# A change to a kernel

A Trainium2 kernel in raw Bass. Each change is traced through the code before it is run; then its result is given, and at the end why.

## The inputs

From the reference program:

~~~python
D_MODEL = 1024
BATCH = 1
SEQ = 1024
DEPTH = 1
CONV_WIDTH = D_MODEL
CONV_K = 3
N_Q_HEADS = 16
N_KV_HEADS = 4
HEAD_DIM = 64
ATTN_WIDTH = N_Q_HEADS * HEAD_DIM
KV_WIDTH = N_KV_HEADS * HEAD_DIM
WINDOW = 128
BLOCK = 128
N_BRANCHES = 2
EPS = 1e-6
NEG_INF = -1e30
IN_SIZES = (CONV_WIDTH, CONV_WIDTH, CONV_WIDTH, CONV_WIDTH,
            ATTN_WIDTH, KV_WIDTH, KV_WIDTH, ATTN_WIDTH,
            N_BRANCHES * D_MODEL)
IN_COLS = sum(IN_SIZES)
SPLIT_POINTS = tuple(int(c) for c in np.cumsum(IN_SIZES)[:-1])
N_MEM = 256
MIX_WIDTH = D_MODEL
POOL_WIDTH = MIX_WIDTH // 2
POOL_GROUPS = 4
POOL_GROUP_DIM = POOL_WIDTH // POOL_GROUPS
POOL_WINDOWS = (2, 4, 8, 16)
GLA_VALUE_WIDTH = MIX_WIDTH - POOL_WIDTH
GLA_KEY_WIDTH = GLA_VALUE_WIDTH // 2
GLA_HEADS = 4
GLA_DK = GLA_KEY_WIDTH // GLA_HEADS
GLA_DV = GLA_VALUE_WIDTH // GLA_HEADS
GLA_GATE_RANK = 16
GLA_GATE_NORMALIZER = 16.0
GLA_CHUNK = 64
OFF_Q = POOL_WIDTH
OFF_K = OFF_Q + GLA_KEY_WIDTH
XATTN_HEADS = 4
def setup_inputs(seed=0):
    out = dict(first_inputs(seed))
    for name, value in second_inputs(seed + 1).items():
        if name != "x":
            out[name + "_2"] = value
    return out
def setup_inputs(seed=0):
    import zlib
    import numpy as np
    out = dict(_drawn_inputs(seed))
    spreads = {}
    factors = {'q_norm_g': 8.0,
     'k_norm_g': 8.0,
     'sinks': 25.643,
     'gate_b': 8.0,
     'gk_b_2': 3.309,
     'gla_norm_w_2': 3.01,
     'norm_xattn_w_2': 8.0,
     'norm_mem_w_2': 7.201,
     'ffn_conv_b_2': 46.766,
     'norm_ffn_w_2': 8.0}
    for name, (base, spread) in spreads.items():
        noise = np.random.default_rng([zlib.crc32(name.encode()), seed]).standard_normal(out[name].shape)
        drawn = base * np.exp(spread * noise) if base else spread * noise
        out[name] = __import__('jax').numpy.asarray(drawn.astype(out[name].dtype))
    for name, factor in factors.items():
        out[name] = (out[name] * factor).astype(out[name].dtype)
    return out
~~~

## The kernel

This version passes the check below. Parts that the changes do not touch are left out, as marked.

~~~python
from contextlib import ExitStack
import concourse.bass as bass
from concourse import mybir
F32 = mybir.dt.float32
F32R = mybir.dt.float32r
U32 = mybir.dt.uint32
ALU = mybir.AluOpType
ACT = mybir.ActivationFunctionType
AX_X = mybir.AxisListType.X
P = 128
D = 1024
S = 1024
KT = D // P
HALF = 512
NB = S // P
EPS = 1e-6
NEG = -1e30
V_C, B_C, C_C, Z_C, Q_C, K_C, V_A, Z_A, G_A, G_B = 0, 8, 16, 24, 32, 40, 42, 44, 52, 60
HEADS, KV, DH = 16, 4, 64
MEM = 256
POOL_WINDOWS = (2, 4, 8, 16)
CHUNK = 64
XHEADS, XD = 4, 256
FF = 2816
FF_TILES = FF // P
# ... lines 26 to 35 stand in the diff
T_QK = T_GL + 1
T_V = T_QK + 4
T_R = T_V + 4
T_WO2 = T_R + 4
T_XQ = T_WO2 + 8
T_MK = T_XQ + 8
T_MV = T_MK + 8
# ... lines 43 to 48 left out
PCOL, _at = {}, 0
for _name, _n in PARAM_ROWS:
    PCOL[_name] = _at
# ... lines 52 to 55 left out
PCOLS = FFW2 + 2 * 2 * FF_TILES
class Tally:
    def __init__(self, eng, sem):
        self.eng, self.sem, self.base, self.n, self.i, self.per = eng, sem, 0, 0, None, 0
# ... lines 60 to 62 left out
    def add(self, ins):
        self.n += 1
        ins.then_inc(self.sem, 1)
    def link(self, ins):
        self.add(ins)
        self.eng.wait_ge(self.sem, self.value())
    def enter(self, i, per, start=0):
        self.base += self.n - start * per
        self.n, self.i, self.per = 0, i, per
    def leave(self, end):
        assert self.n == self.per, (self.n, self.per)
        self.base += self.per * end
        self.n, self.i = 0, None
def hybrid_then_mixer_kernel(nc, x, norm_g, w_in, conv_w, q_norm_g, k_norm_g, sinks, w_conv_out, w_attn_out,
# ... lines 77 to 81 left out
    with ctx:
        def sem(name):
            return ctx.enter_context(nc.semaphore(name))
        BIG = KT * S * 4
# ... lines 86 to 89 left out
        A, B, C, DD, E = (base0 + n * BIG for n in range(5))
        WRING = base0 + 5 * BIG
        def at(name, shape, dtype, offset):
            size = 4
            for n in shape[1:]:
                size *= n
            assert offset + size <= end0, (name, offset + size - end0)
            return nc.alloc_sbuf_tensor_at(name, shape, dtype, offset=offset)
# ... lines 98 to 109 left out
        R = keep("R", [P, S], F32)
# ... lines 111 to 116 left out
        half_sel = keep("half_sel", [P, 2], F32)
        pcol = keep("pcol", [P, PCOLS], F32)
# ... lines 119 to 126 left out
        rq = keep("rq", [P, NB, 2, 4, 2], F32)
# ... lines 128 to 133 left out
        TMP = top[0]
        sq = [at(f"sq{n}", [P, S], F32, TMP + n * 4 * S) for n in range(2)]
        ssum = at("ssum", [P, S], F32, TMP + 8 * S)
        rows = at("rows", [P, 3, P], F32, TMP + 12 * S)
# ... lines 138 to 143 stand in the diff
        xraw = at("xraw", [P, NB, D], F32, C)
        xt32 = at("xt32", [P, KT, S], F32, DD)
        q32 = at("q32", [P, 2, 4, S], F32, C)
        sqq = at("sqq", [P, 2, 4, S], F32, E)
        kT32 = at("kT32", [P, 2, P + S], F32, DD)
        v32 = at("v32", [P, NB + 1, 2 * P], F32, DD + 9216)
# ... lines 150 to 155 left out
        qhi = at("qhi", [P, 2, 4 * P], F32R, E)
        qlo = at("qlo", [P, 2, 4 * P], F32R, E + 4096)
        Sx = [at(f"Sx{n}", [P, 4, 2 * P], F32, E + 8192 + 4096 * n) for n in range(2)]
        pthi = at("pthi", [P, 2, 4 * P], F32R, E + 16384)
# ... lines 160 to 165 stand in the diff
        resid = at("resid", [P, KT, S], F32, DD)
        x2hi = at("x2hi", [P, KT, S], F32R, E)
        x2lo = at("x2lo", [P, KT, S], F32R, C)
        qk32 = at("qk32", [P, 4, S], F32, A)
# ... lines 170 to 222 left out
        bank = [ctx.enter_context(nc.psum_tensor(f"bank{n}", [P, 2, HALF], F32)) for n in range(4)]
        def ps(n):
            return bank[n // 2][:, n % 2, :]
# ... lines 226 to 231 left out
        s_acc = sem("acc_ready")
        s_free = sem("acc_free")
# ... lines 234 to 255 left out
        s_qms = sem("q_mean_square")
        s_qrs = sem("q_root")
        s_vt = sem("v_transposed")
# ... lines 259 to 271 left out
        s_o = sem("o_ready")
        s_od = sem("o_copied")
        s_zt = sem("z_tanh")
        s_zof = sem("z_gated")
        s_zhi = sem("z_hi")
        s_zlo = sem("z_lo")
# ... lines 278 to 283 stand in the diff
        s_mhi = sem("merged_hi")
        s_mlo = sem("merged_lo")
        s_ft = sem("out_transposed")
        s_fc = sem("out_copied")
# ... lines 288 to 339 left out
        s_ffn_tanh = sem("ffn_tanh")
        s_ffn_prod = sem("ffn_prod")
        s_ffn_hi = sem("ffn_hi")
        s_ffn_lo = sem("ffn_lo")
# ... lines 344 to 355 stand in the diff
            holds[0] = (holds[0] + 1) % 8
            if eng.engine == nc.scalar.engine:
                eng.activation(idle_act[:, holds[0]:holds[0] + 1], eps[:, :], ACT.Copy)
            else:
                eng.tensor_copy(idle_dve[:, holds[0]:holds[0] + 1], eps[:, :])
        @block.sync
        def _(sp):
            def load(t, slot, src):
# ... lines 364 to 366 left out
                sp.dma_start(wraw[slot][:, 0:k, :], src).then_inc(s_w[slot], 16)
            def loads(t0, n, *srcs):
                m = len(srcs)
                with sp.Fori(0, n // m) as i:
                    for j, (w, c, step) in enumerate(srcs):
                        load(m * i + (t0 + j), (t0 + j) % 2, w[:, :, bass.ds(i * step + c, 1), :]
                             .rearrange("p k t n -> p k (t n)"))
            n_par = [0]
            def par(dst, src):
                sp.dma_start(dst, src).then_inc(s_par, 16)
# ... lines 377 to 397 left out
            for t, c in ((0, K_C), (1, K_C + 1), (2, V_A), (3, V_A + 1)):
                load(t, t % 2, w1[:, :, c, :])
                if t == 1:
                    for f in range(KT):
# ... lines 402 to 410 stand in the diff
            win2 = w_in_2[0]
            w2p = tiles(win2[:, 0:4 * P])
            w2q = tiles(win2[:, 4 * P:8 * P])
# ... lines 414 to 440 left out
            for n in range(2):
                sp.wait_ge(s_store[n], 16 * NB // 2)
        @block.gpsimd
        def _(pool):
# ... lines 445 to 463 left out
            def sum_squares(n, f, buf):
# ... lines 465 to 469 left out
                else:
                    pool.wait_ge(s_sum, f + 8 * n)
                    pool.tensor_tensor(ssum[:, :], ssum[:, :], sq[buf][:, :], ALU.add).then_inc(s_sum, 1)
# ... lines 473 to 477 left out
            pool.wait_ge(s_sf, KV)
            late_built = Tally(pool, s_late)
            late_built.link(pool.memset(cmask[:, :], 1.0))
            late_built.link(pool.affine_select(out=cmask[:, :], in_=cmask[:, :], compare_op=ALU.is_ge, fill=0.0,
                                               base=0, pattern=[[1, P]], channel_multiplier=-1))
            late_built.link(pool.memset(cmask[0:CHUNK, CHUNK:P], 0.0))
# ... lines 484 to 489 stand in the diff
                    pool.wait_ge(s_back, 16 * n)
                pool.dma_start(resid[:, 2 * n:2 * n + 2, :], spill_v[:, 2 * n:2 * n + 2, :]).then_inc(s_back, 16)
            for f in range(KT):
# ... lines 493 to 495 left out
            pool.wait_ge(s_acc, 2 * T_P)
# ... lines 497 to 499 left out
            pool.wait_ge(s_acc, 2 * T_XQ)
            pool.dma_start(mraw[:, :, :], mem_2[0].rearrange("(b p) d -> p b d", p=P)).then_inc(s_mem_loaded, 16)
            for f in range(KT):
                sum_squares(3, f, f % 2)
            pool.wait_ge(s_acc, 2 * (T_END - KT))
            pool.dma_start(gfin[:, :], norm_final_w_2.rearrange("(a d) -> a d", a=1).broadcast_to([P, D]))\
# ... lines 506 to 517 stand in the diff
                        xh, xl = hi[:, k, h * HALF:(h + 1) * HALF], lo[:, k, h * HALF:(h + 1) * HALF]
                        pe.matmul(acc, whi[slot][:, k, :], xh, start=(k == 0), stop=False)
                        pe.matmul(acc, whi[slot][:, k, :], xl, start=False, stop=False)
                        last = pe.matmul(acc, wlo[slot][:, k, :], xh, start=False, stop=(k == k_tiles - 1))
                    last.then_inc(s_acc, 1)
# ... lines 523 to 561 left out
            pe.wait_ge(s_free, 2 * T_Q)
            for c in range(4):
                for n in range(4):
                    b, f = 2 * c + n // 2, n % 2
# ... lines 566 to 577 stand in the diff
            def scores(b, g):
                gg, q = g // 2, 64 * (g % 2)
                pe.wait_ge(s_plo, 2 * b + (gg + 1))
                if not isinstance(b, int) or 4 * b + g > 0:
                    pe.wait_ge(s_sf, 4 * b + g)
                for hh in range(4):
                    o = ps(4 + hh // 2)[:, (hh % 2) * 2 * P:(hh % 2 + 1) * 2 * P]
                    qh, ql = (w[q:q + 64, gg, hh * P:(hh + 1) * P] for w in (qhi, qlo))
                    kh, kl = (w[q:q + 64, gg, :] for w in (khi, klo))
                    pe.matmul(o, qh, kh, start=True, stop=False)
                    pe.matmul(o, qh, kl, start=False, stop=False)
                    last = pe.matmul(o, ql, kh, start=False, stop=True)
                last.then_inc(s_s, 1)
# ... lines 591 to 599 left out
            def weigh(u, b, g, first=False):
# ... lines 601 to 607 left out
                    pe.matmul(ps(0), vh, ptlo[:, kb, :], start=False, stop=False)
                    last = pe.matmul(ps(0), vl, pthi[:, kb, :], start=False, stop=(kb == 1))
                last.then_inc(s_o, 1)
# ... lines 611 to 621 stand in the diff
            last_u = 4 * NB
            turn(last_u - 2, 0)
            weigh(last_u - 3, NB - 1, 1)
            turn(last_u - 1, 1)
# ... lines 626 to 631 stand in the diff
            with pe.Fori(0, 8) as i:
# ... lines 633 to 645 stand in the diff
            dense(T_P, T_P % 2, x2hi, x2lo, ready=(s_xlo, 8, 1))
            mean_square(1)
            for t in range(T_P + 1, T_QK):
                dense(t, t % 2, x2hi, x2lo)
# ... lines 650 to 707 left out
            def gla_out(b):
# ... lines 709 to 712 left out
                for h in range(4):
# ... lines 714 to 716 left out
                    for c in range(2):
                        lo = m * P + c * CHUNK
# ... lines 719 to 756 left out
            with pe.Fori(0, 4) as i:
                for j in range(2):
                    t, slot = 2 * i + (T_MK + j), (T_MK + j) % 2
                    pe.wait_ge(s_wlo, t + 1)
                    pe.wait_ge(s_free, 2 * t - 2)
                    acc = ps(2 * slot)[:, 0:MEM]
# ... lines 763 to 767 left out
            with pe.Fori(0, 4) as i:
                for j in range(2):
                    t, slot = 2 * i + (T_MV + j), (T_MV + j) % 2
                    pe.wait_ge(s_wlo, t + 1)
                    pe.wait_ge(s_free, 2 * t - 2)
                    for a in range(2):
                        acc = ps(2 * slot)[:, a * P:(a + 1) * P]
# ... lines 775 to 833 left out
            last_u = 4 * XHEADS
# ... lines 835 to 844 left out
            for n in FF_GROUPS:
# ... lines 846 to 855 left out
                with pe.Fori(0, 4) as i:
                    for j in range(2):
                        dense(2 * i + (t + j), (t + j) % 2, fhi, flo, k_tiles=n,
                              ready=(s_ffn_lo, 2 * (done - n), 2))
# ... lines 860 to 871 left out
        def _(act):
            order = Tally(act, s_act)
            def split(t, slot):
                if isinstance(t, int):
                    act.wait_ge(s_w[slot], 16 * (t // 2 + 1))
                else:
                    raise AssertionError("use split_at")
                if t >= 2:
                    act.wait_ge(s_acc, 2 * (t - 1))
                act.activation(whi[slot][:, :, :], wraw[slot][:, :, :], ACT.Copy).then_inc(s_whi, 1)
            def split_at(i, m, t0):
                slot = t0 % 2
                act.wait_ge(s_w[slot], i * (8 * m) + 16 * (t0 // 2 + 1))
                act.wait_ge(s_acc, i * (2 * m) + 2 * (t0 - 1))
                act.activation(whi[slot][:, :, :], wraw[slot][:, :, :], ACT.Copy).then_inc(s_whi, 1)
            def prepare(n, f, buf, src, hi, g):
                act.activation(hi[:, f, :], src[:, f, :], ACT.Copy, scale=pcol[:, g:g + 1]
                               if isinstance(g, int) else pcol[:, bass.ds(g, 1)]).then_inc(s_xhi, 1)
# ... lines 890 to 898 left out
            act.activation(pcol[:, :], ps(7)[:, 0:PCOLS], ACT.Copy).then_inc(s_pcol, 1)
            act.wait_ge(s_pcol, 1)
            for f in range(KT):
                for h in range(2):
                    n = 2 * f + h
                    act.wait_ge(s_xt, n + 1)
                    act.activation(xt32[:, f, h * HALF:(h + 1) * HALF], ps(4 + n % 4), ACT.Copy).then_inc(s_xc, 1)
# ... lines 906 to 917 left out
            for n in range(4):
                act.wait_ge(s_kms, n + 1)
                act.activation(rk[:, n // 2, (n % 2) * HALF:(n % 2 + 1) * HALF], ps(4 + n), ACT.Sqrt,
                               bias=eps[:, 0:1], scale=1.0 / DH).then_inc(s_krs, 1)
            with act.Fori(0, 2) as i:
                for jj in range(4):
# ... lines 924 to 926 left out
                    act.activation(sqq[q:q + 64, bass.ds(i, 1), 2 * j:2 * j + 2, :],
                                   q32[q:q + 64, bass.ds(i, 1), 2 * j:2 * j + 2, :], ACT.Square).then_inc(s_qsq, 1)
            act.wait_ge(s_pad, 2)
            for c in range(4):
                act.wait_ge(s_vt, c + 1)
                act.activation(v32[:, 1 + 2 * c:3 + 2 * c, :], ps(4 + c).rearrange("p (b n) -> p b n", b=2), ACT.Copy)\
# ... lines 933 to 939 stand in the diff
                    hold(act, s_s, 4 * b + (2 * gg - 2))
                cur = slice(0, P) if isinstance(b, int) else bass.ds(b * P, P)
                keys = slice(0, 2 * P) if isinstance(b, int) else bass.ds(b * P, 2 * P)
                act.activation(qhi[:, gg, :].rearrange("p (h n) -> p h n", h=4), q32[:, gg, :, cur], ACT.Copy)
                act.activation(khi[:, gg, :], kT32[:, gg, keys], ACT.Copy).then_inc(s_phi, 1)
            def values_hi(b, gg):
                blocks = slice(0, 2) if isinstance(b, int) else bass.ds(b, 2)
# ... lines 947 to 959 stand in the diff
                if not isinstance(u, int) or u > 0:
                    act.wait_ge(s_o, u)
                act.activation(pthi[:, :, :], bank[3][:, :, :], ACT.Copy).then_inc(s_pthi, 1)
            def keep_o(u, b, g):
                q = 64 * (g % 2)
                cur = slice(b * P, (b + 1) * P) if isinstance(b, int) else bass.ds(b * P, P)
                act.activation(q32[q:q + 64, g // 2, :, cur],
                               ps(0)[q:q + 64, :].rearrange("p (h n) -> p h n", h=4), ACT.Copy).then_inc(s_od, 1)
# ... lines 968 to 993 stand in the diff
                    q, j = 64 * (jj // 2), jj % 2
                    split_at(i, 4, T_Z + jj + 1)
                    for h in range(2):
                        n = 2 * jj + h
                        act.wait_ge(s_free, i * 8 + (2 * T_Z + n + 1))
# ... lines 999 to 1006 left out
                        act.activation(ohi[:, bass.ds(i * 4 + jj, 1), h * HALF:(h + 1) * HALF]
                                       .rearrange("p a n -> p (a n)"), h3[:, :], ACT.Copy).then_inc(s_zhi, 1)
            def gates(i, t0, g0, n0):
                for h in range(2):
                    hold(act, s_free, i * 4 + (2 * t0 + h + 1))
                    act.activation(tv[:, h * HALF:(h + 1) * HALF], tv[:, h * HALF:(h + 1) * HALF], ACT.Tanh,
                                   scale=0.5, bias=hgb[:, bass.ds(i + g0, 1)]).then_inc(s_gt, 1)
            with act.Fori(0, 8) as i:
# ... lines 1015 to 1030 stand in the diff
            for f in range(KT):
                act.wait_ge(s_mg, 2 * f + 2)
                act.activation(mhi[:, f, :], merged[:, f, :], ACT.Copy).then_inc(s_mhi, 1)
            def residual(n, t0, hi, g):
                with act.Fori(0, 4) as i:
                    for j in range(2):
# ... lines 1037 to 1039 left out
                        act.activation(hi[:, bass.ds(f, 1), :], resid[:, bass.ds(f, 1), :], ACT.Copy,
                                       scale=pcol[:, bass.ds(f + g, 1)]).then_inc(s_xhi, 1)
# ... lines 1042 to 1057 left out
            def gate_exps(m):
# ... lines 1059 to 1062 left out
                for h in range(2):
# ... lines 1064 to 1067 left out
                    act.activation(ghalf[:, :], gsum[:, half], ACT.Exp, scale=1.0 / 16).then_inc(s_gk_exp, 1)
                    act.wait_ge(s_gk_used, n + 1)
                    act.activation(ghalf[:, :], gsum[:, half], ACT.Exp, scale=-1.0 / 16)
                    act.activation(gk[:, m, half], gk[:, m, half], ACT.Exp, scale=1.0 / 16).then_inc(s_gk_exp, 1)
# ... lines 1072 to 1087 left out
            def gla_copy(b):
# ... lines 1089 to 1092 left out
                act.activation(gket[b % 2][:, :], ps(5)[:, 0:2 * P], ACT.Copy).then_inc(s_gla_copied, 1)
            def gla_keep(b):
# ... lines 1095 to 1100 left out
                act.activation(go[b % 2][:, :, :], bank[0][:, :, 0:2 * P], ACT.Copy).then_inc(s_gla_o_copied, 1)
            def gla_root(b):
                act.wait_ge(s_gla_o_sum, b + 1)
                act.activation(bank[0][:, :, 2 * P:4 * P], bank[0][:, :, 2 * P:4 * P], ACT.Sqrt, bias=eps[:, 0:1],
                               scale=1.0 / P).then_inc(s_gla_o_root, 1)
            def gla_hi(b):
                act.wait_ge(s_gla_gated, b + 1)
                act.activation(by_half(c2hi[:, 4:8, b * P:(b + 1) * P]),
                               go[b % 2][:, :, :].rearrange("p q (m n) -> p q m n", m=2), ACT.Copy).then_inc(s_gla_hi, 1)
# ... lines 1110 to 1140 left out
            for c in range(4):
                act.wait_ge(s_mem_turned, c + 1)
                for f in range(2 * c, 2 * c + 2):
                    last = act.activation(mthi[:, f, :], ps(4 + c)[:, (f % 2) * MEM:(f % 2 + 1) * MEM], ACT.Copy,
                                          scale=pcol[:, PCOL["norm_mem_w_2"] + f:PCOL["norm_mem_w_2"] + f + 1])
# ... lines 1146 to 1180 left out
            def x_out_hi(u, h, j):
                act.wait_ge(s_x_o, u + 1)
                act.activation(xohi[:, 2 * h:2 * h + 2, 2 * j * P:2 * (j + 1) * P],
                               ps(j % 2).rearrange("p (a n) -> p a n", a=2), ACT.Copy).then_inc(s_x_o_hi, 1)
# ... lines 1185 to 1206 left out
            for n in FF_GROUPS:
                with act.Fori(0, n) as i:
                    for j in range(2):
                        split_at(i, 2, t + j + 1)
                        for h in range(2):
# ... lines 1212 to 1215 left out
                            else:
                                hold(act, s_ffn_prod, i * 2 + (2 * done + h + 1))
                                act.activation(fhi[:, bass.ds(i, 1), h * HALF:(h + 1) * HALF]
                                               .rearrange("p a n -> p (a n)"), yv[:, h * HALF:(h + 1) * HALF],
                                               ACT.Copy).then_inc(s_ffn_hi, 1)
# ... lines 1221 to 1228 left out
            for b in range(NB):
                if b >= 2:
                    act.wait_ge(s_store[b % 2], 16 * (b // 2))
                for c in range(2):
                    n = 2 * b + c
                    act.wait_ge(s_ft, n + 1)
                    act.activation(ot[b % 2][:, c * HALF:(c + 1) * HALF], ps(4 + n % 4), ACT.Copy).then_inc(s_fc, 1)
# ... lines 1236 to 1239 left out
                act.activation(stats[:, 2 + b % 2:3 + b % 2], stats[:, b % 2:b % 2 + 1], ACT.Sqrt, bias=eps[:, 0:1],
                               scale=1.0 / D).then_inc(s_out_squared, 1)
        @block.vector
        def _(dve):
            order = Tally(dve, s_dve)
            def split(t, slot):
# ... lines 1246 to 1255 stand in the diff
                fs = slice(f, f + 1) if isinstance(f, int) else bass.ds(f, 1)
                gs = slice(g, g + 1) if isinstance(g, int) else bass.ds(g, 1)
                dve.scalar_tensor_tensor(out=lo[:, fs, :], in0=src[:, fs, :], scalar=pcol[:, gs],
                                         in1=hi[:, fs, :].bitcast(F32), op0=ALU.mult, op1=ALU.subtract)\
                    .then_inc(s_xlo, 1)
            def inverse(n):
                for h in range(2):
                    dve.wait_ge(s_rs, 2 * n + h + 1)
                    dve.reciprocal(R[:, h * HALF:(h + 1) * HALF], ps(4 + h)).then_inc(s_r, 1)
# ... lines 1265 to 1277 left out
            for t in range(4):
                if t:
                    split(t + 1, (t + 1) % 2)
                for h in range(2):
                    dst = (kraw if t < 2 else vraw)[:, t % 2, h * HALF:(h + 1) * HALF]
                    evac(t, h, t % 2, dst).then_inc(s_free, 1)
            dve.wait_ge(s_krs, 4)
            with dve.Fori(0, 2) as i:
                order.enter(i, 2)
                for jj in range(4):
                    t, slot = i * 4 + (T_Q + jj), (T_Q + jj) % 2
# ... lines 1289 to 1297 left out
                    for h in range(2):
                        for s in range(2):
                            dst = q32[q:q + 64, bass.ds(i, 1), 2 * j + s, h * HALF:(h + 1) * HALF]\
                                .rearrange("p a n -> p (a n)")
                            ins = evac(t, h, slot, dst, (64 * s, 64 * s + 64))
                        ins.then_inc(s_free, 1)
# ... lines 1304 to 1308 left out
            def unit_lo(b, gg):
                cur = slice(0, P) if isinstance(b, int) else bass.ds(b * P, P)
                keys = slice(0, 2 * P) if isinstance(b, int) else bass.ds(b * P, 2 * P)
                dve.wait_ge(s_phi, 2 * b + (gg + 1))
# ... lines 1313 to 1316 left out
            def values_lo(b, gg):
                blocks = slice(0, 2) if isinstance(b, int) else bass.ds(b, 2)
                dve.wait_ge(s_vhi, 2 * b + (gg + 1))
                dve.tensor_tensor(vlo[:, gg, :, :], v32[:, blocks, gg * P:(gg + 1) * P],
                                  vhi[:, gg, :, :].bitcast(F32), ALU.subtract).then_inc(s_vlo, 1)
            def maxima(b, g, par):
                u = 4 * b + g
                if not isinstance(b, int) or g >= 2:
                    dve.wait_ge(s_t, u - 1)
                hold(dve, s_s, u + 1)
                mask = mask_first if isinstance(b, int) else mask_rest
                for hh in range(4):
                    h = 4 * g + hh
                    last = dve.tensor_tensor_reduce(
                        Sx[par][:, hh, :], ps(4 + hh // 2)[:, (hh % 2) * 2 * P:(hh % 2 + 1) * 2 * P], mask[:, :],
                        rqb[par][:, hh:hh + 1], sink[:, h:h + 1], ALU.add, ALU.max, mx[par][:, hh:hh + 1])
                last.then_inc(s_sf, 1)
                dve.wait_ge(s_sf, u + 1)
                dve.tensor_scalar(nm[par][:, :], mx[par][:, :], -1.0, None, ALU.mult)
                dve.tensor_tensor(sd[par][:, :], sink[:, 4 * g:4 * g + 4], mx[par][:, :], ALU.subtract)\
                    .then_inc(s_neg, 1)
            def load_rq(b, g, par):
                bs = slice(0, 1) if isinstance(b, int) else bass.ds(b, 1)
                order.add(dve.tensor_copy(rqb[par][:, :], rq[:, bs, g // 2, :, g % 2]
                                          .rearrange("p a h -> p (a h)")))
                dve.wait_ge(order.sem, order.value())
            def normalise(u, par):
# ... lines 1344 to 1346 left out
                for hh in range(4):
                    last = dve.tensor_scalar(Sx[par][:, hh, :], Sx[par][:, hh, :], den[par][:, hh:hh + 1], None,
                                             ALU.mult)
                last.then_inc(s_p, 1)
            def turned_lo(u):
# ... lines 1352 to 1380 stand in the diff
                    t, slot = i * 4 + (T_Z + jj), (T_Z + jj) % 2
                    split(t + 1, 1 - slot)
                    for h in range(2):
                        n = 2 * jj + h
                        evac(t, h, slot, h1[:, :]).then_inc(s_free, 1)
                        dve.wait_ge(s_zt, i * 8 + (n + 1))
                        dve.wait_ge(s_free, i * 8 + (2 * T_Z + n + 1))
# ... lines 1388 to 1392 left out
                        fs = bass.ds(i * 4 + jj, 1)
                        dve.tensor_tensor(olo[:, fs, h * HALF:(h + 1) * HALF].rearrange("p a n -> p (a n)"), h3[:, :],
                                          ohi[:, fs, h * HALF:(h + 1) * HALF].rearrange("p a n -> p (a n)")
# ... lines 1396 to 1406 stand in the diff
                        dve.wait_ge(s_acc, i * 4 + (2 * t0 + 2 + h + 1))
                        dve.scalar_tensor_tensor(out=h1[:, :], in0=tv[:, h * HALF:(h + 1) * HALF], scalar=1.0,
                                                 in1=ps(2 * ((t0 + 1) % 2) + h), op0=ALU.add, op1=ALU.mult)\
                            .then_inc(s_free, 1)
                        dve.wait_ge(s_free, i * 4 + (2 * t0 + 2 + h + 1))
                        m = merged[:, bass.ds(i, 1), h * HALF:(h + 1) * HALF].rearrange("p a n -> p (a n)")
                        if last:
                            dve.scalar_tensor_tensor(out=m, in0=h1[:, :], scalar=0.5, in1=m, op0=ALU.mult,
                                                     op1=ALU.add).then_inc(s_mg, 1)
# ... lines 1416 to 1461 stand in the diff
                dve.tensor_tensor(mlo[:, f, :], merged[:, f, :], mhi[:, f, :].bitcast(F32), ALU.subtract)\
                    .then_inc(s_mlo, 1)
            def residual(n, t0, hi, lo, g):
                with dve.Fori(0, 4) as i:
                    for j in range(2):
                        t, slot = 2 * i + (t0 + j), (t0 + j) % 2
# ... lines 1468 to 1471 left out
                        for h in range(2):
                            dve.wait_ge(s_acc, 2 * t + (h + 1))
                            r = resid[:, bass.ds(f, 1), h * HALF:(h + 1) * HALF].rearrange("p a n -> p (a n)")
                            dve.tensor_tensor(r, ps(2 * slot + h), r, ALU.add).then_inc(s_free, 1)
# ... lines 1476 to 1481 left out
            for g, w in enumerate(POOL_WINDOWS):
                t, slot = T_P + g, (T_P + g) % 2
                if g:
                    split(t + 1, 1 - slot)
                for h in range(2):
                    evac(t, h, slot, pool32[:, g, h * HALF:(h + 1) * HALF]).then_inc(s_free, 1)
                dve.wait_ge(s_free, 2 * t + 2)
                src, step, bufs = pool32[:, g, :], 1, (pa, pb)
                while step < w:
                    dst = bufs[0][:, :]
# ... lines 1492 to 1502 left out
            for h in range(2):
                evac(T_GL, h, T_GL % 2, glow[:, h * HALF:(h + 1) * HALF], (0, 16)).then_inc(s_free, 1)
# ... lines 1505 to 1511 left out
            def put(n, dst):
                for h in range(2):
                    evac(n, h, n % 2, dst[:, h * HALF:(h + 1) * HALF]).then_inc(s_free, 1)
            put(T_QK, qk32[:, 0, :])
            def log_gates(m):
                b = PCOL["gk_b_2"] + m
                for h in range(2):
# ... lines 1519 to 1522 left out
                    dve.scalar_tensor_tensor(out=ghalf[:, :], in0=gsum[:, half], scalar=2.0, in1=gk[:, m, half],
                                             op0=ALU.mult, op1=ALU.subtract).then_inc(s_gl_min, 1)
# ... lines 1525 to 1548 left out
            for n in range(T_QK + 1, T_WO2):
                split(n + 1, (n + 1) % 2)
                dst = qk32[:, n - T_QK, :] if n < T_V else gv32[:, n - T_V, :] if n < T_R else r32[:, qm(n - T_R), :]
# ... lines 1552 to 1797 left out
~~~

## The check

Each version is built for the chip and then run in the instruction-level simulator with its race detector on. The run must end, and the outputs must be finite and agree with the reference within bounds. A version can fail by a data race, a semaphore race, a deadlock, NaN or inf, wrong values, a read of memory that it has not written, or a refusal by the build. The simulator fills memory that was never written with NaN and refuses most reads of bytes that still belong to an earlier tile. The race detector takes semaphore waits and drains, with what follows from them, as order. Queue order serves between TensorE's matmuls and transposes, except in the row-tile case below; on another engine it does not order a compute instruction's write after an earlier compute instruction's read, whatever the distance. It also counts as data races, when nothing orders them, two engines on one PSUM bank and 32-partition quadrant, reads included; two matmuls from different row tiles of one tiling mode into one bank and quadrant; and two Pool instructions in which different Q7 cores both read or both write the same 16 partitions, the cores being counted from each operand's start partition. A wait on an engine's compute instruction covers its earlier compute instructions. Most reads of SBUF or PSUM bytes last written under another tensor's name are refused, padding included.

## Change 1, to the kernel above

~~~diff
--- before.py
+++ after.py
@@ -26,10 +26,10 @@
 FF_GROUPS = (8, 8, 6)
 T_KV = 0
 T_Q = T_KV + 4
-T_Z = T_Q + 8
+T_CONV = T_Q + 8
+T_Z = T_CONV + 32
 T_YB = T_Z + 8
-T_CONV = T_YB + 16
-T_YA = T_CONV + 32
+T_YA = T_YB + 16
 T_WO = T_YA + 16
 T_P = T_WO + 8
 T_GL = T_P + 4
@@ -138,6 +138,8 @@
         vraw = at("vraw", [P, 2, S], F32, TMP)
         tv = at("tv", [P, S], F32, TMP)
         cv = at("cv", [P, S + 2], F32, TMP + 4 * S)
+        zt = at("zt", [P, S], F32, E + 24576)
+        th = at("th", [P, S], F32, E + 28672)
         h1, h2, h3 = (at(f"h{n}", [P, HALF], F32, TMP + 8 * S + 32 + 2048 * n) for n in range(3))
         xhi = at("xhi", [P, KT, S], F32R, A)
         xlo = at("xlo", [P, KT, S], F32R, B)
@@ -160,6 +162,7 @@
         ptlo = at("ptlo", [P, 2, 4 * P], F32R, E + 20480)
         ohi = at("ohi", [P, KT, S], F32R, DD)
         olo = at("olo", [P, KT, S], F32R, E)
+        yc32 = at("yc32", [P, KT, S], F32, E)
         merged = at("merged", [P, KT, S], F32, C)
         mhi = at("mhi", [P, KT, S], F32R, A)
         mlo = at("mlo", [P, KT, S], F32R, B)
@@ -278,6 +281,8 @@
         s_gt = sem("gate_tanh")
         s_ct = sem("conv_tanh")
         s_cof = sem("conv_gated")
+        s_conv_stored = sem("conv_stored")
+        s_conv_back = [sem(f"conv_back{n}") for n in range(4)]
         s_chi = sem("conv_hi")
         s_clo = sem("conv_lo")
         s_mg = sem("merged_ready")
@@ -344,12 +349,14 @@
         s_gfin_loaded = sem("gfin_loaded")
         s_out_squared = sem("out_squared")
         s_out_normed = sem("out_normed")
+        CONV_BANKS = ((1, 2), (3, 2))
         CONSTS, LATE_CONSTS = 15, 19
         def tiles(w):
             return w.rearrange("(k p) (t n) -> p k t n", p=P, n=P)
         w1 = tiles(w_in[0])
         spill = nc.dram_tensor("x_spill", [P, KT * S], F32).ap()
         spill_v = spill.rearrange("p (k s) -> p k s", k=KT)
+        conv_spill = nc.dram_tensor("conv_spill", [P, KT * S], F32).ap().rearrange("p (k s) -> p k s", k=KT)
         block = ctx.enter_context(nc.Block())
         def hold(eng, sem, value):
             eng.wait_ge(sem, value)
@@ -402,9 +409,9 @@
                         sp.wait_ge(s_xc, 2 * f + 2)
                         sp.dma_start(spill_v[:, f, :], xt32[:, f, :]).then_inc(s_spill, 16)
             loads(T_Q, 8, (w1, Q_C, 2), (w1, Q_C + 1, 2))
+            loads(T_CONV, 32, (w1, V_C, 1), (w1, C_C, 1), (w1, B_C, 1), (w1, Z_C, 1))
             loads(T_Z, 8, (w1, Z_A, 2), (w1, Z_A + 1, 2))
             loads(T_YB, 16, (w1, G_B, 1), (tiles(w_attn_out[0]), 0, 1))
-            loads(T_CONV, 32, (w1, V_C, 1), (w1, C_C, 1), (w1, B_C, 1), (w1, Z_C, 1))
             loads(T_YA, 16, (w1, G_A, 1), (tiles(w_conv_out[0]), 0, 1))
             wo = tiles(w_out[0])
             loads(T_WO, 8, (wo, 0, 2), (wo, 1, 2))
@@ -484,6 +491,15 @@
             for n in range(16):
                 late_built.link(pool.memset(rcnt[:, n:n + 1], 1.0 / (n + 1)))
             assert late_built.n == LATE_CONSTS
+            with pool.Fori(0, KT) as i:
+                pool.wait_ge(s_cof, i + 1)
+                pool.dma_start(conv_spill[:, bass.ds(i, 1), :].rearrange("p a n -> p (a n)"), tv[:, :])\
+                    .then_inc(s_conv_stored, 16)
+            pool.wait_ge(s_conv_stored, 16 * KT)
+            pool.wait_ge(s_acc, 2 * T_YA)
+            for n in range(4):
+                pool.dma_start(yc32[:, 2 * n:2 * n + 2, :], conv_spill[:, 2 * n:2 * n + 2, :])\
+                    .then_inc(s_conv_back[n], 16)
             pool.wait_ge(s_acc, 2 * T_WO)
             for n in range(4):
                 if n:
@@ -506,12 +522,14 @@
                 .then_inc(s_gfin_loaded, 16)
         @block.tensor
         def _(pe):
-            def dense(t, slot, hi, lo, k_tiles=KT, ready=None, before=None):
+            def dense(t, slot, hi, lo, k_tiles=KT, ready=None, banks=None):
                 pe.wait_ge(s_wlo, t + 1)
                 for h in range(2):
-                    if not isinstance(t, int) or t >= 2:
+                    if banks is not None and h == 1:
+                        pe.wait_ge(s_free, 2 * t)
+                    elif not isinstance(t, int) or t >= 2:
                         pe.wait_ge(s_free, 2 * t + (h - 3))
-                    acc = ps(2 * slot + h)
+                    acc = ps(2 * slot + h if banks is None else banks[slot][h])
                     for k in range(k_tiles):
                         if ready is not None and h == 0:
                             pe.wait_ge(ready[0], ready[1] + ready[2] * (k + 1))
@@ -566,12 +584,12 @@
                     last = pe.transpose(ps(4 + c)[:, n * P:(n + 1) * P], vraw[:, f, b * P:(b + 1) * P], ident[:, :])
                 last.then_inc(s_vt, 1)
             pe.wait_ge(s_qsq, 8)
-            pe.wait_ge(s_free, 2 * T_Z)
+            pe.wait_ge(s_free, 2 * T_CONV)
             for b in range(NB):
                 for gg in range(2):
                     for hh in range(4):
                         c = ((b * 2 + gg) * 4 + hh) * 2
-                        last = pe.matmul(ps(1)[:, c:c + 2], sqq[:, gg, hh, b * P:(b + 1) * P], half_sel[:, :],
+                        last = pe.matmul(ps(0)[:, c:c + 2], sqq[:, gg, hh, b * P:(b + 1) * P], half_sel[:, :],
                                          start=True, stop=True)
             last.then_inc(s_qms, 1)
             pe.wait_ge(s_v, 4)
@@ -611,11 +629,12 @@
             def attend(b):
                 for g in range(KV):
                     u = 4 * b + g
-                    scores(b, g)
                     if not isinstance(b, int) or g >= 2:
                         turn(u - 2, g % 2, first=isinstance(u, int) and u == 2)
                     if not isinstance(b, int) or g >= 3:
                         weigh(u - 3, b if g == 3 else b - 1, (g - 3) % 4, first=isinstance(u, int) and u == 3)
+                    dense(u + T_CONV, g % 2, xhi, xlo, banks=CONV_BANKS)
+                    scores(b, g)
             attend(0)
             with pe.Fori(1, NB) as b:
                 attend(b)
@@ -626,6 +645,7 @@
             weigh(last_u - 2, NB - 1, 2)
             weigh(last_u - 1, NB - 1, 3)
             pe.wait_ge(s_od, last_u)
+            pe.wait_ge(s_free, 2 * T_Z)
             with pe.Fori(0, 4) as i:
                 for j in range(2):
                     dense(2 * i + (T_Z + j), (T_Z + j) % 2, xhi, xlo)
@@ -633,13 +653,9 @@
                 dense(2 * i + T_YB, T_YB % 2, xhi, xlo)
                 pe.wait_ge(s_zlo, 17)
                 dense(2 * i + (T_YB + 1), (T_YB + 1) % 2, ohi, olo)
-            with pe.Fori(0, 16) as i:
-                for j in range(2):
-                    dense(2 * i + (T_CONV + j), (T_CONV + j) % 2, xhi, xlo)
             with pe.Fori(0, 8) as i:
                 dense(2 * i + T_YA, T_YA % 2, xhi, xlo)
-                pe.wait_ge(s_clo, 16)
-                dense(2 * i + (T_YA + 1), (T_YA + 1) % 2, ohi, olo)
+                dense(2 * i + (T_YA + 1), (T_YA + 1) % 2, ohi, olo, ready=(s_clo, 0, 1))
             with pe.Fori(0, 4) as i:
                 for j in range(2):
                     dense(2 * i + (T_WO + j), (T_WO + j) % 2, mhi, mlo, ready=(s_mlo, 0, 1))
@@ -933,7 +949,7 @@
                     .then_inc(s_v, 1)
             act.wait_ge(s_v, 4)
             act.wait_ge(s_qms, 1)
-            act.activation(rq[:, :, :, :, :].rearrange("p b g h s -> p (b g h s)"), ps(1)[:, 0:P], ACT.Sqrt,
+            act.activation(rq[:, :, :, :, :].rearrange("p b g h s -> p (b g h s)"), ps(0)[:, 0:P], ACT.Sqrt,
                            bias=eps[:, 0:1], scale=1.0 / DH).then_inc(s_qrs, 1)
             def unit_hi(b, gg):
                 if not isinstance(b, int):
@@ -947,13 +963,11 @@
                 if not isinstance(b, int):
                     hold(act, s_o, 4 * b + (2 * gg - 2))
                 act.activation(vhi[:, gg, :, :], v32[:, blocks, gg * P:(gg + 1) * P], ACT.Copy).then_inc(s_vhi, 1)
-            def exps(u, par, weighed=None):
+            def exps(u, par):
                 act.wait_ge(s_neg, u + 1)
                 for hh in range(4):
                     act.activation(Sx[par][:, hh, :], Sx[par][:, hh, :], ACT.Exp, bias=nm[par][:, hh:hh + 1],
                                    accum_out=sums[par][:, hh:hh + 1])
-                if weighed is not None:
-                    act.wait_ge(s_o, weighed + 1)
                 act.activation(es[par][:, :], sd[par][:, :], ACT.Exp).then_inc(s_exp, 1)
             def turned_hi(u):
                 act.wait_ge(s_t, u + 1)
@@ -968,26 +982,32 @@
             def attend(b):
                 for g in range(KV):
                     u = 4 * b + g
+                    if isinstance(b, int):
+                        split(T_CONV + g + 1, (T_CONV + g + 1) % 2)
+                    else:
+                        split_at(b, 4, T_CONV + g + 1)
                     if g % 2 == 0:
                         unit_hi(b, g // 2)
                     else:
                         values_hi(b, g // 2)
-                    if isinstance(b, int):
-                        exps(u, g % 2)
-                    else:
-                        exps(u, g % 2, weighed=u - 4)
-                        keep_o(u - 4, b - 1, g)
                     if not isinstance(b, int) or g >= 2:
                         turned_hi(u - 2)
+                    if not isinstance(b, int) or g >= 3:
+                        keep_o(u - 3, b if g == 3 else b - 1, (g - 3) % 4)
+                    exps(u, g % 2)
+                    if g == 3:
+                        act.wait_ge(s_free, 8 * b + (2 * T_CONV + 8))
+                        act.activation(th[:, :], zt[:, :], ACT.Tanh, scale=0.5).then_inc(s_ct, 1)
             attend(0)
             with act.Fori(1, NB) as b:
                 attend(b)
             last_u = 4 * NB
-            for g in range(KV):
-                act.wait_ge(s_o, last_u - 3 + g)
-                keep_o(last_u - 4 + g, NB - 1, g)
-                if g < 2:
-                    turned_hi(last_u - 2 + g)
+            turned_hi(last_u - 2)
+            keep_o(last_u - 3, NB - 1, 1)
+            turned_hi(last_u - 1)
+            keep_o(last_u - 2, NB - 1, 2)
+            act.wait_ge(s_o, last_u)
+            keep_o(last_u - 1, NB - 1, 3)
             act.wait_ge(s_od, last_u)
             with act.Fori(0, 2) as i:
                 for jj in range(4):
@@ -1015,16 +1035,13 @@
                 split_at(i, 2, T_YB + 1)
                 gates(i, T_YB, 8, 0)
                 split_at(i, 2, T_YB + 2)
-            with act.Fori(0, 8) as i:
-                for j in range(4):
-                    split_at(i, 4, T_CONV + j + 1)
-                for h in range(2):
-                    act.wait_ge(s_free, i * 8 + (2 * T_CONV + 6 + h + 1))
-                    act.activation(h2[:, :], h1[:, :], ACT.Tanh, scale=0.5).then_inc(s_ct, 1)
-                    hold(act, s_cof, i * 2 + (h + 1))
-                    act.activation(ohi[:, bass.ds(i, 1), h * HALF:(h + 1) * HALF].rearrange("p a n -> p (a n)"),
-                                   h3[:, :], ACT.Copy).then_inc(s_chi, 1)
-            with act.Fori(0, 8) as i:
+            split(T_YA + 1, (T_YA + 1) % 2)
+            for f in range(KT):
+                act.wait_ge(s_conv_back[f // 2], 16)
+                act.activation(ohi[:, f, :], yc32[:, f, :], ACT.Copy).then_inc(s_chi, 1)
+            gates(0, T_YA, 0, 16)
+            split(T_YA + 2, T_YA % 2)
+            with act.Fori(1, 8) as i:
                 split_at(i, 2, T_YA + 1)
                 gates(i, T_YA, 0, 16)
                 split_at(i, 2, T_YA + 2)
@@ -1246,10 +1263,11 @@
                 dve.wait_ge(s_whi, t + 1)
                 dve.tensor_tensor(wlo[slot][:, :, :], wraw[slot][:, :, :], whi[slot][:, :, :].bitcast(F32),
                                   ALU.subtract).then_inc(s_wlo, 1)
-            def evac(t, h, slot, dst, parts=(0, P)):
+            def evac(t, h, slot, dst, parts=(0, P), bank_at=None):
                 dve.wait_ge(s_acc, 2 * t + (h + 1))
                 lo, hi = parts
-                ins = dve.tensor_tensor(dst, ps(2 * slot + h)[lo:hi, :], R[lo:hi, h * HALF:(h + 1) * HALF], ALU.mult)
+                acc = ps(2 * slot + h if bank_at is None else bank_at)
+                ins = dve.tensor_tensor(dst, acc[lo:hi, :], R[lo:hi, h * HALF:(h + 1) * HALF], ALU.mult)
                 return ins
             def lower(n, f, src, hi, lo, g):
                 dve.wait_ge(s_xhi, f + (8 * n + 1))
@@ -1352,29 +1370,60 @@
                 dve.wait_ge(s_pthi, u + 1)
                 dve.tensor_tensor(ptlo[:, :, :], bank[3][:, :, :], pthi[:, :, :].bitcast(F32), ALU.subtract)\
                     .then_inc(s_ptlo, 1)
+            CW = PCOL["conv_w"]
+            hs = [slice(h * HALF, (h + 1) * HALF) for h in range(2)]
+            def conv_part(b, g):
+                t = 4 * b + (T_CONV + g)
+                if g == 0 and not isinstance(b, int):
+                    dve.wait_ge(s_conv_stored, b * 16)
+                dst = (tv, zt, zt, zt)[g]
+                for h in range(2):
+                    evac(t, h, 0, dst[:, hs[h]], bank_at=CONV_BANKS[g % 2][h]).then_inc(s_free, 1)
+                dve.wait_ge(s_free, 8 * b + (2 * (T_CONV + g) + 2))
+                if g == 1:
+                    order.link(dve.tensor_tensor(cv[:, 2:2 + S], zt[:, :], tv[:, :], ALU.mult))
+                    tap = [pcol[:, (slice(CW + 8 * n, CW + 8 * n + 1) if isinstance(b, int)
+                                    else bass.ds(b + (CW + 8 * n), 1))] for n in range(3)]
+                    order.link(dve.tensor_scalar(tv[:, :], cv[:, 0:S], tap[0], None, ALU.mult))
+                    for n in (1, 2):
+                        order.link(dve.scalar_tensor_tensor(out=tv[:, :], in0=cv[:, n:n + S], scalar=tap[n],
+                                                            in1=tv[:, :], op0=ALU.mult, op1=ALU.add))
+                if g == 2:
+                    order.link(dve.tensor_tensor(tv[:, :], zt[:, :], tv[:, :], ALU.mult))
+                if g == 3:
+                    dve.wait_ge(s_ct, b + 1)
+                    order.link(dve.scalar_tensor_tensor(out=zt[:, :], in0=th[:, :], scalar=1.0, in1=zt[:, :],
+                                                        op0=ALU.add, op1=ALU.mult))
+                    dve.scalar_tensor_tensor(out=tv[:, :], in0=zt[:, :], scalar=0.5, in1=tv[:, :],
+                                             op0=ALU.mult, op1=ALU.mult).then_inc(s_cof, 1)
+                    dve.wait_ge(s_cof, b + 1)
             def attend(b):
                 for g in range(KV):
                     u = 4 * b + g
+                    split(u + (T_CONV + 1), (g + 1) % 2)
                     if g % 2 == 0:
                         unit_lo(b, g // 2)
                     else:
                         values_lo(b, g // 2)
-                    load_rq(b, g, g % 2)
-                    maxima(b, g, g % 2)
                     if not isinstance(b, int) or g >= 1:
                         normalise(u - 1, (g - 1) % 2)
                     if not isinstance(b, int) or g >= 2:
                         turned_lo(u - 2)
+                    load_rq(b, g, g % 2)
+                    maxima(b, g, g % 2)
+                    conv_part(b, g)
+            dve.wait_ge(s_vt, 4)
+            dve.memset(cv[:, 0:2], 0.0).then_inc(s_zlo, 1)
+            dve.wait_ge(s_zlo, 1)
             attend(0)
             with dve.Fori(1, NB) as b:
-                order.enter(b, 12, 1)
+                order.enter(b, 18, 1)
                 attend(b)
                 order.leave(NB)
             last_u = 4 * NB
             normalise(last_u - 1, 1)
             turned_lo(last_u - 2)
             turned_lo(last_u - 1)
-            dve.memset(cv[:, 0:2], 0.0).then_inc(s_zlo, 1)
             with dve.Fori(0, 2) as i:
                 order.enter(i, 8)
                 for jj in range(4):
@@ -1396,11 +1445,15 @@
                                           .bitcast(F32), ALU.subtract).then_inc(s_zlo, 1)
                 order.leave(2)
             def branch(t0, n0, last):
-                with dve.Fori(0, 8) as i:
-                    order.enter(i, 0 if last else 2)
+                def tile(i):
                     split(2 * i + (t0 + 1), (t0 + 1) % 2)
                     for h in range(2):
                         evac(2 * i + t0, h, t0 % 2, tv[:, h * HALF:(h + 1) * HALF]).then_inc(s_free, 1)
+                    if last and isinstance(i, int):
+                        for f in range(KT):
+                            dve.wait_ge(s_chi, f + 1)
+                            dve.tensor_tensor(olo[:, f, :], yc32[:, f, :], ohi[:, f, :].bitcast(F32),
+                                              ALU.subtract).then_inc(s_clo, 1)
                     split(2 * i + (t0 + 2), t0 % 2)
                     for h in range(2):
                         dve.wait_ge(s_gt, i * 2 + (n0 + h + 1))
@@ -1416,46 +1469,14 @@
                             dve.wait_ge(s_mg, i * 2 + (h + 1))
                         else:
                             order.link(dve.tensor_scalar(m, h1[:, :], 0.5, None, ALU.mult))
+                if last:
+                    tile(0)
+                with dve.Fori(1 if last else 0, 8) as i:
+                    order.enter(i, 0 if last else 2)
+                    tile(i)
                     order.leave(8)
+            dve.wait_ge(s_conv_stored, 16 * KT)
             branch(T_YB, 0, False)
-            CW = PCOL["conv_w"]
-            with dve.Fori(0, 8) as i:
-                order.enter(i, 9)
-                hs = [slice(h * HALF, (h + 1) * HALF) for h in range(2)]
-                t = 4 * i
-                split(t + (T_CONV + 1), 1)
-                for h in range(2):
-                    evac(t + T_CONV, h, 0, tv[:, hs[h]]).then_inc(s_free, 1)
-                split(t + (T_CONV + 2), 0)
-                for h in range(2):
-                    evac(t + (T_CONV + 1), h, 1, h1[:, :]).then_inc(s_free, 1)
-                    dve.wait_ge(s_free, i * 8 + (2 * T_CONV + 2 + h + 1))
-                    order.link(dve.tensor_tensor(cv[:, 2 + h * HALF:2 + (h + 1) * HALF], h1[:, :], tv[:, hs[h]],
-                                                 ALU.mult))
-                tap = [pcol[:, bass.ds(i + (CW + 8 * n), 1)] for n in range(3)]
-                order.link(dve.tensor_scalar(tv[:, :], cv[:, 0:S], tap[0], None, ALU.mult))
-                for n in (1, 2):
-                    order.link(dve.scalar_tensor_tensor(out=tv[:, :], in0=cv[:, n:n + S], scalar=tap[n],
-                                                        in1=tv[:, :], op0=ALU.mult, op1=ALU.add))
-                split(t + (T_CONV + 3), 1)
-                for h in range(2):
-                    evac(t + (T_CONV + 2), h, 0, h1[:, :]).then_inc(s_free, 1)
-                    dve.wait_ge(s_free, i * 8 + (2 * T_CONV + 4 + h + 1))
-                    order.link(dve.tensor_tensor(tv[:, hs[h]], h1[:, :], tv[:, hs[h]], ALU.mult))
-                split(t + (T_CONV + 4), 0)
-                for h in range(2):
-                    evac(t + (T_CONV + 3), h, 1, h1[:, :]).then_inc(s_free, 1)
-                    dve.wait_ge(s_ct, i * 2 + (h + 1))
-                    dve.wait_ge(s_free, i * 8 + (2 * T_CONV + 6 + h + 1))
-                    order.link(dve.scalar_tensor_tensor(out=h2[:, :], in0=h2[:, :], scalar=1.0, in1=h1[:, :],
-                                                        op0=ALU.add, op1=ALU.mult))
-                    dve.scalar_tensor_tensor(out=h3[:, :], in0=h2[:, :], scalar=0.5, in1=tv[:, hs[h]],
-                                             op0=ALU.mult, op1=ALU.mult).then_inc(s_cof, 1)
-                    dve.wait_ge(s_chi, i * 2 + (h + 1))
-                    dve.tensor_tensor(olo[:, bass.ds(i, 1), hs[h]].rearrange("p a n -> p (a n)"), h3[:, :],
-                                      ohi[:, bass.ds(i, 1), hs[h]].rearrange("p a n -> p (a n)").bitcast(F32),
-                                      ALU.subtract).then_inc(s_clo, 1)
-                order.leave(8)
             branch(T_YA, 16, True)
             for f in range(KT):
                 dve.wait_ge(s_mhi, f + 1)
~~~

### Trace

1. Hunks in order.
 - Tile order: T_CONV=12, T_Z=44, T_YB=52, T_YA=68, T_WO=84. All are even, so slot parity stays.
 - New buffers: `zt` at E+24576, `th` at E+28672, `yc32` at E.
 - New semaphores: `s_conv_stored` and four `s_conv_back`. `CONV_BANKS` and DRAM `conv_spill` are added.
 - SP moves the CONV loads ahead of Z. Pool stores eight `tv` tiles and later reloads them.
 - PE: `dense` gets `banks`, q mean squares move to ps(0), conv tiles enter `attend`, and the YA tile waits on `s_clo` per k.
 - ACT: splits enter `attend`, `keep_o` runs one unit earlier, `weighed` goes, `th` is made, and YA's first tile is peeled.
 - DVE: `conv_part`, reordered `attend`, 18 order counts, early `cv` memset, peeled `tile(0)`.

2. Weight pipeline. The Q loop ends with tile 12 split. Iteration u splits tile 12+u+1, so u=0 gives 13 and u=31 gives 44=T_Z. Z's last split is 52, YB's is 68, and YA's peel makes 69 and 70. ACT at b=1, g=0 waits `s_acc` 8+2·12=32, which is tiles 0..15 complete; tile 17 reuses tile 15's slot. The load wait is 32+16·7=144 on slot 1, the ninth load there, which is tile 17. The counts match.

3. Conv banks. An even tile uses ps(1), ps(2); an odd one ps(3), ps(2). Can the shared ps(2) be overwritten unread? Half 1 waits `s_free` 2t, meaning both halves of tile t-1 are evacuated. Half 0 waits 2t-3, the first half of tile t-2, the last user of that bank. The first conv tile follows `pe.wait_ge(s_free, 2 * T_CONV)`. Scores use ps(4), ps(5), turned weights ps(6), ps(7), outputs ps(0). Before Z, PE waits `s_od` 32 and `s_free` 88, so all four ordinary accumulator banks are free.

4. Mean squares in ps(0). ACT reads it into `rq`; the next writer is weigh(0). That weigh consumes `ptlo`; DVE makes `ptlo` after `s_pthi`, which ACT signals after the `rq` activation. The weigh's own waits are in left-out lines, but conv never touches ps(0), and the relation between the mean-square read and the first weigh follows the printed `s_pthi` chain.

5. Attention cycle, unit u. PE does turn(u-2), weigh(u-3), dense, scores(u). ACT does split, hi parts, turned_hi(u-2), keep_o(u-3), exps(u). DVE does split, lo parts, normalise(u-1), turned_lo(u-2), maxima(u), conv.
 Is there a cycle? turn(u-2) needs normalise(u-2), from DVE iteration u-1. turned_hi(u-2) needs `s_o` u-2, which is weigh(u-3), fed by turned_lo(u-3) from iteration u-1. dense needs the split at DVE iteration u-1 and conv_part(u-1). maxima(u) needs scores(u), and exps(u) needs maxima(u). At g=3 DVE waits `s_ct`; ACT reaches it after exps(u), whose `s_neg` came before conv_part. No edge points forward.

6. Is keep_o(u-3) missing a wait now? For u=3, turned_hi(1) waits `s_o` 1 and keep_o(0) reads weigh(0). For u=16, turned_hi(14) waits 14, exactly weigh(13). Tail: turned_hi(30) waits 30 then keep_o(29); turned_hi(31) waits 31 then keep_o(30); an explicit 32 precedes keep_o(31). Block arguments for u=4: b-1=0, g=1, right.
 The overwritten q32 columns were read by unit_hi and unit_lo of the same block; `s_phi`/`s_plo` lead to scores, then through the chain to `s_o`.

7. The removed `weighed` wait: what did it guard? It gated the old keep_o(u-4). For Sx, maxima(u) waits `s_t` u-1 and exps(u) waits `s_neg`. `es[par]` was read by normalise(u-2), before maxima(u) on DVE, whose `s_neg` covers it. `nm`, `sd` and `mx` are rewritten after normalise(u-1) waits on ACT's exps.

8. Scratch bytes. `tv` and `cv` cover `vraw`; PE's reads end at `s_vt` 4, waited before the memset. The memset is awaited with `s_zlo` 1, and the total 17 wanted by PE remains 1+16. `zt` and `th` lie in `sqq`; its matmuls precede the conv dense whose `s_acc` DVE awaits. `ptlo` ends at exactly E+24576. Buffers on left-out lines cannot be placed there from the print.

9. conv_part by hand. b=0: V to tv, `s_free` 26 awaited. C to zt, awaited 28; cv product, three taps, each linked. B to zt, awaited 30, multiplied into tv. Z to zt, awaited 32; ACT waits the same 24+8=32, writes `th`, then DVE gates. The arithmetic equals the removed block. ACT's rewrite of `th` follows a later DVE `s_free`, which covers the old read. DVE overwrites zt only after `s_ct`.
 b=1: tv is written after `s_conv_stored` 16. Pool's store i follows `s_cof` i+1, so only one store is in flight; increments of different DMAs cannot mix. b=7 waits 112.

10. Does Pool reach its loop in time? It first waits `s_sf` 4, reached at u=3, before DVE block 1 asks for a store. No cycle.

11. Order count: 18 expected. load_rq gives 4, conv 4+1+1=6, total 10. The old constant 12 less 4 leaves 8 for four normalise calls, so 18. attend(0) adds 16; `enter` subtracts one `per` at start 1, so the mismatch is absorbed.

12. Z then overwrites E with `olo`. DVE has awaited `s_ct` and `s_cof` for zt and th. Z does not use tv; before YB, DVE awaits `s_conv_stored` 128.

13. Reload. Pool waits the store total and `s_acc` 136, so all YB matmuls have read `olo` and `ohi`. Each reload pair has its own semaphore. ACT waits it and writes `ohi`; DVE waits `s_chi` f+1 and writes `olo` from `yc32` at identical addresses. Is this a read under a foreign name? The last writer of slice f is the DMA under `yc32`, and ACT has already read it. The elementwise in-place subtraction aligns input and output.

14. YA peel. ACT: split 69, eight copies, gates, split 70 after `s_acc` 138. DVE: split 69, evacuate 68, eight `olo`, split 70. PE tile 69 waits `s_clo` 1..8, all supplied. `gates(0, ...)` and `tile(0)` form ordinary integer slices. YB's last reads of tv and h1 are closed by the `s_free` wait and the merged link before YA rewrites them. The branch adds zero order counts when last.

15. The PSUM page's rule, two engines never on one bank and quadrant, holds: conv evacuations and PE writes are separated by steps 3's waits. DMA stores and loads are F32 SBUF/DRAM, legal on Pool.

16. No fault was found. The riskiest access is the aliased `olo` over `yc32`, closed by `dve.wait_ge(s_chi, f + 1)` and the Pool wait on `2 * T_YA`. Next is ps(2), closed by `pe.wait_ge(s_free, 2 * t)`. What remains is in left-out lines. The forecast is a pass.

Verdict before the run: it passes the check (chance of passing: 80 in 100).

### Result

The version passed the check.

## Why change 1 passed

A near version failed with a data race:

~~~text
PsumBankConflict: PSUM bank conflict (core 0): Activation READ(bank0) and the earlier PE WRITE(bank0) both use PSUM bank 1, partitions 0-31, and nothing orders them: the earlier instruction is PE instruction #747 and engine Activation is only synchronized with PE instructions through #729.
Prior Instruction I-1594 :  PE Matmult out=[dt.float32@bank0_set+512:[[1024, 128], [1, 512]]] in=[dt.float32r@xhi_88_set+5120:[[8192, 128], [1, 512]], dt.float32r@wlo0_53_set+640:[[1024, 128], [1, 128]]] start_tensor_calc=False stop_tensor_calc=False tile_size=(128, 128) tile_position=(0, 0) 
[cut]
~~~

From that version to this one:

~~~diff
--- before.py
+++ after.py
@@ -590,5 +590,5 @@
                     for hh in range(4):
                         c = ((b * 2 + gg) * 4 + hh) * 2
-                        last = pe.matmul(ps(1)[:, c:c + 2], sqq[:, gg, hh, b * P:(b + 1) * P], half_sel[:, :],
+                        last = pe.matmul(ps(0)[:, c:c + 2], sqq[:, gg, hh, b * P:(b + 1) * P], half_sel[:, :],
                                          start=True, stop=True)
             last.then_inc(s_qms, 1)
@@ -950,5 +950,5 @@
             act.wait_ge(s_v, 4)
             act.wait_ge(s_qms, 1)
-            act.activation(rq[:, :, :, :, :].rearrange("p b g h s -> p (b g h s)"), ps(1)[:, 0:P], ACT.Sqrt,
+            act.activation(rq[:, :, :, :, :].rearrange("p b g h s -> p (b g h s)"), ps(0)[:, 0:P], ACT.Sqrt,
                            bias=eps[:, 0:1], scale=1.0 / DH).then_inc(s_qrs, 1)
             def unit_hi(b, gg):
@@ -1476,4 +1476,5 @@
                     tile(i)
                     order.leave(8)
+            dve.wait_ge(s_conv_stored, 16 * KT)
             branch(T_YB, 0, False)
             branch(T_YA, 16, True)
~~~

The easiest break was the bank holding the q mean squares. ACT reads it for `rq`. In `attend(0)` PE now issues `dense(u + T_CONV, g % 2, xhi, xlo, banks=CONV_BANKS)` before `scores(b, g)`. The first conv tile, 12, is even, so its first half goes to ps(1).

The near version kept the mean squares in `ps(1)`. Its message names that pair: Activation's read of bank 1 and a PE write at `bank0_set+512`. Offsets `xhi`+5120 and `wlo0`+640 are both k=5 of a slot-0 tile's first half, likely tile 12. Activation was synchronized with PE only through #729, likely the mean-square matmuls behind `s_qms`; nothing made PE wait for the read.

Now both sides use `ps(0)`, which `CONV_BANKS` never names. Its next writer is weigh(0), issued after scores(0), whose `pe.wait_ge(s_plo, 2 * b + (gg + 1))` follows DVE's wait on `s_phi`. ACT signals `s_phi` after the `rq` read, and a wait covers earlier ACT instructions. The `s_plo` increment itself is left out. The deciding rule, one bank and quadrant for two engines only when ordered, is in the message, the check and the Trainium skill's PSUM page.

The near diff also adds `dve.wait_ge(s_conv_stored, 16 * KT)`, which keeps YB's writes of `tv` behind the last store. A version lacking only that wait was not run.

The trace in hindsight. The forecast was right. Step 4 decided it: the mean squares sit in ps(0), "conv never touches ps(0)", and the next writer follows ACT's read. It leaned on weigh's left-out waits; the earlier `s_plo` wait in scores(0) gives a mostly printed chain.

Step 12 closed the second difference, `s_conv_stored` 128. Recounted, 18 order counts (4+6+8), 16 for `attend(0)`, and `s_acc` 136 and 138 hold. Step 16 ranked `olo` over `yc32` and ps(2) as riskiest, though the near run broke at the mean-square bank.

Steps 7, 8 and 12 rested partly on left-out lines: normalise's waits, unplaced buffers in E, and Z's body. The simulator pass settles these doubts for the checker, not for the chip.

To carry over. When matmuls move ahead of work they used to follow, check each PSUM bank they write for another engine's read still pending, and find the wait by which PE learns that the read is done.
